# Macaron block: gated feed-forwards around a long-convolution and attention mixer

A Trainium2 kernel in Tile, and a series of changes to it. Each change is traced through the code, then its result is given.

The kernel runs a gated feed-forward, a mixer of gated long convolution and biased attention, and a second gated feed-forward, for 512 rows of width 1024. Python generators yield estimated TensorE ("P") and VectorE ("V") costs, and `Merge.run` interleaves them into one code order, by start time, then priority, then spawn number. Most matrix products split fp32 operands into F32R high and low parts and sum three matmuls in PSUM; `Weights` streams blocks through two `wr`, three `wh` and three `wl` slots. All PSUM tiles share the tag `ps` with eight slots, and each RMS normalisation but the last is a row scale applied when a product is evacuated, once `rstd` has fired its event. Data dependencies and slot releases are tracked per tile, so what the code must get right is the order in which tiles of a tag are first written against the reads that release them.

## The inputs

The reference program's inputs, by name, type and shape:

~~~text
x: float32 [1, 512, 1024]
ffn1_norm_g: float32 [1024]
ffn1_w_gate: float32 [1024, 2816]
ffn1_w_up: float32 [1024, 2816]
ffn1_w_down: float32 [2816, 1024]
mix_norm_g: float32 [1024]
w_in: float32 [1024, 3072]
hy_conv_w: float32 [3, 1536]
hy_conv_b: float32 [1536]
hy_filt_w1: float32 [33, 64]
hy_filt_b1: float32 [64]
hy_filt_w2: float32 [64, 64]
hy_filt_b2: float32 [64]
hy_filt_w3: float32 [64, 64]
hy_filt_b3: float32 [64]
hy_filt_w_out: float32 [64, 2048]
hy_filt_freq: float32 [64]
hy_filt_skip: float32 [2, 512]
hy_out_norm_g: float32 [512]
attn_out_norm_g: float32 [512]
w_out: float32 [1024, 1024]
ffn2_norm_g: float32 [1024]
ffn2_w_gate: float32 [1024, 2816]
ffn2_w_up: float32 [1024, 2816]
ffn2_w_down: float32 [2816, 1024]
final_norm_g: float32 [1024]
~~~

## The kernel

This version passes the check below.

~~~python
import math
from contextlib import ExitStack
import numpy as np
import concourse.bass as bass
import concourse.tile as tile
from concourse import mybir
from concourse.masks import make_identity
from concourse._compat import with_exitstack
F32 = mybir.dt.float32
F32R = mybir.dt.float32r
AF = mybir.ActivationFunctionType
ALU = mybir.AluOpType
PSUM = bass.MemoryType.PSUM
DRAM = bass.MemoryType.DRAM
P = 128
S = 512
D = 1024
DT = D // P
FF = 2816
FT = FF // P
HALF = FT // 2
C = 512
CT = C // P
HD = 64
NH = 8
EPS = 1e-6
BIG = 1e30
PAIRS = ((0, 2), (1, 3))
EMB = 33
FW = 64
CW = 256
NG1, NGM, NGH, NGA, NG2, NGF, NCW, NCB = 0, 8, 16, 20, 24, 32, 40, 76
NCOL = 88
WR, WB, HQ, SB, UC, ZB, X1B = 2, 3, 3, 3, 3, 3, 3
TWO_PI = 2.0 * math.pi
SLOW = 1.1
class Ctx:
    pass
class Event:
    t = None
class Merge:
    def __init__(self):
        self.clk = {"P": 0.0, "V": 0.0}
        self.live = []
        self.now = 0.0
        self.n = 0
    def spawn(self, gen, prio):
        self.n += 1
        s = [prio, self.n, gen, self.now, None]
        self.live.append(s)
        self._step(s)
    def fire(self, ev):
        ev.t = self.now
    def _step(self, s):
        s[4] = next(s[2], None)
        if s[4] is None:
            self.live.remove(s)
    def run(self):
        while self.live:
            best = None
            for s in list(self.live):
                req = s[4]
                while req is not None and req[0] == "W" and req[1].t is not None:
                    s[3] = self.now = max(s[3], req[1].t)
                    self._step(s)
                    req = s[4]
                if req is None or req[0] == "W":
                    continue
                key = (max(s[3], self.clk[req[0]]), s[0], s[1])
                if best is None or key < best[0]:
                    best = (key, s)
            if best is None:
                if not self.live:
                    break
                if any(s[4][0] != "W" or s[4][1].t is not None for s in self.live):
                    continue
                raise RuntimeError("streams wait for each other")
            (start, _, _), s = best
            req = s[4]
            cost = req[1] * (SLOW if req[0] == "V" else 1.0)
            self.clk[req[0]] = start + cost
            s[3] = self.now = start + cost + (req[2] if len(req) > 2 else 0.4)
            self._step(s)
def mm3(nc, ps, lhs, rhs, start, stop):
    (lh, ll), (rh, rl) = lhs, rhs
    nc.tensor.matmul(ps, lh, rh, start=start, stop=False)
    nc.tensor.matmul(ps, lh, rl, start=False, stop=False)
    nc.tensor.matmul(ps, ll, rh, start=False, stop=stop)
def wblk(w, i, n=P):
    return w[0][:, i * n:(i + 1) * n], w[1][:, i * n:(i + 1) * n]
class Weights:
    def __init__(self, g, srcs):
        self.g, self.srcs = g, srcs
        self.raw, self.hi, self.lo, self.i = {}, {}, {}, 0
    def load(self, i):
        if i < len(self.srcs) and i not in self.raw:
            self.raw[i] = self.g.wp.tile([P, 1024], F32, tag="wr", name="wr", bufs=WR)
            self.g.nc.sync.dma_start(self.raw[i], self.srcs[i])
    def high(self, i):
        if i < len(self.srcs) and i not in self.hi:
            self.load(i)
            self.hi[i] = self.g.wp.tile([P, 1024], F32R, tag="wh", name="wh", bufs=WB)
            self.g.nc.scalar.activation(self.hi[i], self.raw[i], AF.Copy)
    def low(self, i):
        if i < len(self.srcs) and i not in self.lo:
            self.high(i)
            self.lo[i] = self.g.wp.tile([P, 1024], F32R, tag="wl", name="wl", bufs=WB)
            self.g.nc.vector.tensor_tensor(out=self.lo[i], in0=self.raw[i],
                                           in1=self.hi[i].bitcast(F32), op=ALU.subtract)
    def take(self):
        i = self.i
        self.i += 1
        for j in range(i, i + WB - 1):
            self.low(j)
        self.high(i + WB - 1)
        return self.hi[i], self.lo[i]
    def tick(self):
        i = self.i
        yield "V", 1.15
        self.low(i + WB - 2)
        for j in range(i + WB - 1, i + WB - 1 + WR):
            self.load(j)
def gained(g, src, col):
    nc = g.nc
    hi = g.wp.tile([P, S], F32R, tag="xh", name="xh", bufs=DT)
    lo = g.wp.tile([P, S], F32R, tag="xl", name="xl", bufs=DT)
    sc = g.cols[:, col:col + 1]
    nc.scalar.activation(hi, src, AF.Copy, scale=sc)
    nc.vector.scalar_tensor_tensor(out=lo, in0=src, scalar=sc, in1=hi.bitcast(F32),
                                   op0=ALU.mult, op1=ALU.subtract)
    return hi, lo
class SumSq:
    def __init__(self, g):
        self.g, self.acc, self.last = g, None, None
    def add(self, src, last=False):
        g = self.g
        if self.acc is None:
            self.acc = g.wp.tile([P, S], F32, tag="ssq", name="ssq", bufs=2)
            g.nc.scalar.activation(self.acc, src, AF.Square)
            return
        sq = g.wp.tile([P, S], F32, tag="sq", name="sq", bufs=2)
        g.nc.scalar.activation(sq, src, AF.Square)
        if last:
            self.last = sq
        else:
            g.nc.gpsimd.tensor_tensor(out=self.acc, in0=self.acc, in1=sq, op=ALU.add)
    def rstd(self, n, lag, res, m=None, ev=None, keep=True):
        g, nc = self.g, self.g.nc
        yield "V", 0.0, lag
        yield "P", 1.7
        pc = psum(g, "pc")
        parts = [t for t in (self.acc, self.last) if t is not None]
        for b in range(4):
            for i, t in enumerate(parts):
                nc.tensor.matmul(pc[:, b:b + 1], t[:, b * P:(b + 1) * P], g.ones[:, 0:1],
                                 start=i == 0, stop=i == len(parts) - 1)
        yield "V", 0.7, 2.0
        std = g.wp.tile([P, 4], F32, tag="std", name="std", bufs=2)
        nc.scalar.activation(std, pc[:, 0:4], AF.Sqrt, bias=g.eps, scale=1.0 / n)
        rc = g.wp.tile([P, 4], F32, tag="rc", name="rc", bufs=2)
        nc.vector.reciprocal(rc, std)
        dg = g.wp.tile([P, S], F32, tag="sq", name="dg", bufs=2)
        for b in range(4):
            nc.vector.tensor_scalar_mul(dg[:, b * P:(b + 1) * P], g.ident, rc[:, b:b + 1])
        yield "P", 0.9
        pb = psum(g, "pb")
        nc.tensor.matmul(pb, g.ones, dg, start=True, stop=True)
        res["rc"], res["rb"] = rc, pb
        if keep:
            yield "V", 0.0, 0.9
            res["rb"] = g.wp.tile([P, S], F32, tag="rb", name="rb", bufs=2)
            nc.scalar.copy(res["rb"], pb)
        if ev is not None:
            m.fire(ev)
def psum(g, name):
    return g.ps.tile([P, S], F32, tag="ps", name=name)
def ffn(g, m, fp, xg, nrm, nev, done):
    nc = g.nc
    evs = {}
    def evac(ft, pg, pu, ev):
        yield "W", nev
        yield "V", 2.4, 1.0
        rb = nrm["rb"]
        z = fp.tile([P, S], F32, tag="z", name="z", bufs=2)
        u = fp.tile([P, S], F32, tag="u", name="u", bufs=2)
        nc.vector.tensor_tensor(out=z, in0=pg, in1=rb, op=ALU.mult)
        nc.scalar.activation(z, z, AF.Silu)
        nc.vector.tensor_tensor(out=u, in0=pu, in1=rb, op=ALU.mult)
        nc.vector.tensor_tensor(out=u, in0=u, in1=z, op=ALU.mult)
        hi = fp.tile([P, S], F32R, tag="gh", name="gh", bufs=HALF)
        lo = fp.tile([P, S], F32R, tag="gl", name="gl", bufs=HALF)
        nc.scalar.activation(hi, u, AF.Copy)
        nc.vector.tensor_tensor(out=lo, in0=u, in1=hi.bitcast(F32), op=ALU.subtract)
        gt[ft] = (hi, lo)
        m.fire(ev)
    def devac(d, ps, last):
        yield "V", 0.7
        nc.vector.scalar_tensor_tensor(out=g.x[d], in0=ps, scalar=0.5, in1=g.x[d],
                                       op0=ALU.mult, op1=ALU.add)
        if last:
            yield "V", 0.7, 1.0
            done(d)
    gt = {}
    for h in range(2):
        for f in range(HALF):
            pgu = []
            for _ in range(2):
                wc = g.w.take()
                ps = psum(g, "pgu")
                for k in range(DT):
                    if k == 3:
                        m.spawn(g.w.tick(), 0)
                    if k % 2 == 0:
                        yield "P", 1.3, 0.0
                    mm3(nc, ps, wblk(wc, k), xg[k], k == 0, k == DT - 1)
                pgu.append(ps)
            ev = evs[h, f] = Event()
            m.spawn(evac(f, *pgu, ev), 0)
        wc, used = None, 8
        for d in range(DT):
            ps = psum(g, "pd")
            for k in range(HALF):
                if used == 8:
                    wc, used = g.w.take(), 0
                if used == 3:
                    m.spawn(g.w.tick(), 0)
                if d == 0:
                    yield "W", evs[h, k]
                yield "P", 0.65, 0.0
                mm3(nc, ps, wblk(wc, used), gt[k], k == 0, k == HALF - 1)
                used += 1
            m.spawn(devac(d, ps, h == 1), 0)
def split_tab(g, pool, name, src):
    nc = g.nc
    raw = g.wp.tile([P, 1024], F32, tag="wr", name="tabraw", bufs=WR)
    nc.sync.dma_start(raw, src)
    hi = pool.tile([P, 1024], F32R, tag=name + "h", name=name + "h", bufs=1)
    lo = pool.tile([P, 1024], F32R, tag=name + "l", name=name + "l", bufs=1)
    nc.scalar.activation(hi, raw, AF.Copy)
    nc.vector.tensor_tensor(out=lo, in0=raw, in1=hi.bitcast(F32), op=ALU.subtract)
    return hi, lo
def sin_layer(g, pool, out, ps, n, b, fr):
    nc = g.nc
    a = pool.tile([P, S], F32, tag="ff", name="fa", bufs=1)
    t = pool.tile([P, S], F32, tag="dec", name="ft", bufs=1)
    nc.vector.tensor_scalar(out=a[:n], in0=ps[:n], scalar1=b, scalar2=fr, op0=ALU.add, op1=ALU.mult)
    magic = 12582912.0
    nc.vector.tensor_scalar(out=t[:n], in0=a[:n], scalar1=1.0 / TWO_PI, scalar2=magic,
                            op0=ALU.mult, op1=ALU.add)
    nc.vector.tensor_scalar_add(t[:n], t[:n], -magic)
    c1 = 6.28125
    c2 = float(np.float32(np.round((TWO_PI - c1) * 2.0 ** 21) / 2.0 ** 21))
    c3 = float(np.float32(TWO_PI - c1 - c2))
    for c in (c1, c2, c3):
        nc.vector.scalar_tensor_tensor(out=a[:n], in0=t[:n], scalar=-c, in1=a[:n],
                                       op0=ALU.mult, op1=ALU.add)
    nc.vector.tensor_scalar(out=a[:n], in0=a[:n], scalar1=3.1415925, scalar2=-3.1415925,
                            op0=ALU.min, op1=ALU.max)
    nc.scalar.activation(out[:n], a[:n], AF.Sin)
def filters(g, pool, tpool, a):
    nc = g.nc
    yield "V", 2.3, 6.0
    g.ftab = split_tab(g, tpool, "ftab", a["ftab"])
    g.itab = split_tab(g, tpool, "itab", a["itab"])
    fq = pool.tile([P, 4], F32, tag="fq", name="fq", bufs=1)
    nc.sync.dma_start(fq, a["fcol"])
    zt = pool.tile([P, S], F32, tag="fr", name="zt", bufs=1)
    nc.sync.dma_start(zt[:EMB], a["zpos"])
    w1 = pool.tile([P, FW], F32, tag="w1", name="w1", bufs=1)
    nc.sync.dma_start(w1[:EMB], a["fw1"])
    w2 = pool.tile([P, 3 * FW], F32, tag="w2", name="w2", bufs=1)
    nc.sync.dma_start(w2[:FW], a["fw23"])
    yield "P", 0.9
    ps = psum(g, "pf")
    nc.tensor.matmul(ps[:FW], w1[:EMB], zt[:EMB], start=True, stop=True)
    yield "V", 4.0, 6.0
    h1 = pool.tile([P, S], F32, tag="fr", name="h1", bufs=1)
    sin_layer(g, pool, h1, ps, FW, fq[:FW, 1:2], fq[:FW, 0:1])
    yield "P", 0.9
    ps = psum(g, "pf")
    nc.tensor.matmul(ps[:FW], w2[:FW, 0:FW], h1[:FW], start=True, stop=True)
    yield "V", 4.0, 6.0
    h2 = pool.tile([P, S], F32, tag="fr", name="h2", bufs=1)
    sin_layer(g, pool, h2, ps, FW, fq[:FW, 2:3], fq[:FW, 0:1])
    yield "P", 0.9
    ps = psum(g, "pf")
    nc.tensor.matmul(ps, w2[:FW, FW:3 * FW], h2[:FW], start=True, stop=True)
    yield "V", 4.0, 6.0
    h3 = pool.tile([P, S], F32, tag="fr", name="h3", bufs=1)
    sin_layer(g, pool, h3, ps, P, fq[:, 3:4], fq[:, 0:1])
    yield "V", 1.0, 2.0
    nc.vector.memset(h3[FW:P, 0:1], 0.0)
    hs = [pool.tile([P, S], F32R, tag=f"hd{i}", name=f"hd{i}", bufs=1) for i in range(4)]
    nc.scalar.activation(hs[0], h3, AF.Copy)
    nc.vector.tensor_tensor(out=hs[1], in0=h3, in1=hs[0].bitcast(F32), op=ALU.subtract)
    for i in range(2):
        nc.scalar.copy(hs[2 + i][0:FW], hs[i][0:FW].bitcast(F32))
        nc.scalar.mul(hs[2 + i][FW:P], hs[i][FW:P].bitcast(F32), -1.0)
    for o in range(2):
        wr = pool.tile([P, C], F32, tag="fr", name="fwr", bufs=1)
        nc.sync.dma_start(wr, a["fwo"][o])
        yield "V", 0.0, 4.0
        wh = pool.tile([P, C], F32R, tag="fwh", name="fwh", bufs=1)
        wl = pool.tile([P, C], F32R, tag="fwl", name="fwl", bufs=1)
        yield "V", 0.6, 1.0
        nc.scalar.activation(wh, wr, AF.Copy)
        nc.vector.tensor_tensor(out=wl, in0=wr, in1=wh.bitcast(F32), op=ALU.subtract)
        sk = pool.tile([P, C], F32, tag="fr", name="sk", bufs=1)
        nc.sync.dma_start(sk[0:1], a["skip"][:, o * C:(o + 1) * C])
        acc = {}
        for r in range(4):
            dec = pool.tile([P, C], F32, tag="dec", name="dec", bufs=1)
            nc.sync.dma_start(dec, a["decay"][r])
            for i in range(2):
                yield "P", 0.65
                ps = psum(g, "pf")
                b = slice(r * P, (r + 1) * P)
                mm3(nc, ps, (hs[2 * i][:, b], hs[2 * i + 1][:, b]), (wh, wl), True, True)
                yield "V", 1.2, 1.2
                f = pool.tile([P, C], F32, tag="ff", name="ff", bufs=1)
                nc.vector.tensor_tensor(out=f, in0=ps, in1=dec, op=ALU.mult)
                if r == 0 and i == 0:
                    nc.vector.scalar_tensor_tensor(out=f[0:1], in0=sk[0:1], scalar=1.0 / 512.0,
                                                   in1=f[0:1], op0=ALU.mult, op1=ALU.add)
                fh = pool.tile([P, C], F32R, tag="fh", name="fh", bufs=1)
                fl = pool.tile([P, C], F32R, tag="fl", name="fl", bufs=1)
                nc.scalar.activation(fh, f, AF.Copy)
                nc.vector.tensor_tensor(out=fl, in0=f, in1=fh.bitcast(F32), op=ALU.subtract)
                for ii in ((i,) if r % 2 == 0 else (i, 1 - i)):
                    yield "P", 0.65
                    ps = psum(g, "pf")
                    t = slice((2 * r + ii) * P, (2 * r + ii + 1) * P)
                    mm3(nc, ps, (g.ftab[0][:, t], g.ftab[1][:, t]), (fh, fl), True, True)
                    yield "V", 0.6
                    hp = lambda n: pool.tile([P, C], F32, tag="H", name="H" + n, bufs=8)
                    if r in (0, 1):
                        acc[r, i, ii] = hp("a")
                        nc.scalar.copy(acc[r, i, ii], ps)
                        continue
                    d = acc[r - 2, i, ii]
                    if i == ii:
                        s = acc[i, ii, r - 2, "s"] = hp("s") if r == 2 else d
                        nc.vector.tensor_tensor(out=s, in0=d, in1=ps, op=ALU.add)
                    if i != ii or r == 2:
                        nc.vector.tensor_tensor(out=d, in0=d, in1=ps, op=ALU.subtract)
        hd = g.hdram[o]
        def put(row, slot, src):
            for h in range(2):
                nc.sync.dma_start(hd[row, h][:, slot * CW:(slot + 1) * CW], src[:, h * CW:(h + 1) * CW])
        for i, row, slot, op, u, v in (
                (0, 0, 0, ALU.add, (0, 0, 0, "s"), (0, 0, 1, "s")),
                (1, 1, 1, ALU.add, (1, 1, 0, "s"), (1, 1, 1, "s")),
                (0, 0, 1, ALU.subtract, (0, 0, 0, "s"), (0, 0, 1, "s")),
                (1, 2, 1, ALU.subtract, (1, 1, 0, "s"), (1, 1, 1, "s")),
                (0, 3, 0, ALU.add, (0, 0, 0), (1, 0, 1)),
                (1, 4, 1, ALU.add, (0, 1, 1), (1, 1, 0)),
                (0, 3, 1, ALU.subtract, (0, 0, 0), (1, 0, 1)),
                (1, 4, 0, ALU.subtract, (1, 1, 0), (0, 1, 1))):
            yield "V", 0.6, 2.0
            ho = pool.tile([P, C], F32, tag=("ff", "dec")[i], name="ho", bufs=1)
            nc.vector.tensor_tensor(out=ho, in0=acc[u], in1=acc[v], op=op)
            put(row, slot, ho)
            if row in (1, 2):
                hn = pool.tile([P, C], F32, tag="hn", name="hn", bufs=1)
                nc.scalar.mul(hn, ho, -1.0)
                put(row, 0, hn)
def conv_tile(g, pool, ps, ft, out):
    nc = g.nc
    u = pool.tile([P, S], F32, tag="ur", name="ur", bufs=3)
    nc.vector.tensor_tensor(out=u, in0=ps, in1=g.nm["rb"], op=ALU.mult)
    w = [g.cols[:, NCW + 12 * i + ft:NCW + 12 * i + ft + 1] for i in range(3)]
    nc.scalar.activation(out, u, AF.Identity, scale=w[1], bias=g.cols[:, NCB + ft:NCB + ft + 1])
    for i, (o0, o1, u0) in ((0, (128, 512, 0)), (0, (1, 128, 384)),
                            (2, (0, 384, 128)), (2, (384, 511, 1))):
        nc.vector.scalar_tensor_tensor(out=out[:, o0:o1], in0=u[:, u0:u0 + o1 - o0], scalar=w[i],
                                       in1=out[:, o0:o1], op0=ALU.mult, op1=ALU.add)
def split_to(g, hi, lo, src):
    g.nc.scalar.activation(hi, src, AF.Copy)
    g.nc.vector.tensor_tensor(out=lo, in0=src, in1=hi.bitcast(F32), op=ALU.subtract)
def to_time(g, srcs, pr):
    ps = psum(g, "ptr")
    for rr in range(2):
        for c in range(2):
            b = PAIRS[pr][rr]
            g.nc.tensor.transpose(ps[:, rr * CW + c * P: rr * CW + (c + 1) * P],
                                  srcs[c][:, b * P:(b + 1) * P], g.ident)
    return ps
def spectrum(g, pool, z, hsrc, half, m, free, freed):
    nc, v = g.nc, g.nc.vector
    tt = lambda o, a, b, op: v.tensor_tensor(out=o, in0=a, in1=b, op=op)
    ADD, SUB, MUL = ALU.add, ALU.subtract, ALU.mult
    xt = lambda n: pool.tile([P, 2 * CW], F32, tag="X", name="X" + n, bufs=8)
    lo_, hi_ = slice(0, CW), slice(CW, 2 * CW)
    def fwd(r):
        zz = z[r % 2]
        b = slice((r // 2) * CW, (r // 2 + 1) * CW)
        ps = psum(g, "pfw")
        for i in range(2):
            t = slice((2 * r + i) * P, (2 * r + i + 1) * P)
            mm3(nc, ps[:, i * CW:(i + 1) * CW], (g.ftab[0][:, t], g.ftab[1][:, t]),
                (zz[0][:, b], zz[1][:, b]), True, True)
        return ps
    yield "P", 1.3
    p0, p2 = fwd(0), fwd(2)
    yield "W", free
    yield "V", 1.2
    d, s = xt("d"), xt("s")
    nc.scalar.copy(d, p0)
    tt(s, d, p2, ADD)
    tt(d, d, p2, SUB)
    yield "P", 1.3
    p1, p3 = fwd(1), fwd(3)
    yield "V", 1.3
    t, e = xt("t"), xt("e")
    nc.scalar.copy(t, p1)
    tt(e, t, p3, SUB)
    tt(t, t, p3, ADD)
    def hload(row):
        h = pool.tile([P, 2 * CW], F32, tag="hq", name="hq", bufs=HQ)
        nc.sync.dma_start(h, hsrc[row, half])
        return h
    v3 = lambda x: x.rearrange("p (i c) -> p i c", i=2)
    swap = lambda x: v3(x)[:, ::-1, :]
    h02 = hload(0)
    y = {}
    for q, op in ((0, ADD), (2, SUB)):
        hi = hload(1 + q // 2)
        yield "V", 2.4
        x = xt("x")
        tt(x, s, t, op)
        m1, m2 = xt("m1"), xt("m2")
        tt(v3(m1), v3(x), h02[:, (q // 2) * CW:(q // 2 + 1) * CW].unsqueeze(1).to_broadcast([P, 2, CW]), MUL)
        tt(v3(m2), swap(x), v3(hi), MUL)
        tt(m1, m1, m2, ADD)
        y[q] = m1
    ha, hb = hload(3), hload(4)
    yield "V", 1.2
    xa = xt("xa")
    tt(v3(xa), v3(d), swap(e), ADD)
    tt(v3(d), v3(d), swap(e), SUB)
    xb = d
    yield "V", 1.8
    m1, m2 = xt("m1"), xt("m2")
    tt(m1, xa, ha, MUL)
    tt(v3(m2), swap(xb), v3(hb), MUL)
    tt(m1, m1, m2, ADD)
    ya = m1
    yield "V", 1.8
    m1, m2 = xt("m1"), xt("m2")
    tt(v3(m1), v3(xb), swap(ha), MUL)
    tt(v3(m2), swap(xa), swap(hb), MUL)
    tt(m1, m1, m2, SUB)
    yb = m1
    yield "V", 1.2
    f, p = xt("f"), xt("p")
    tt(f, y[0], y[2], ADD)
    tt(p, ya, yb, ADD)
    def parts(a, b):
        out = []
        for op in (ADD, SUB):
            s = xt("so")
            tt(v3(s), v3(a), b, op)
            sh = pool.tile([P, 2 * CW], F32R, tag="Sh", name="Sh", bufs=SB)
            nc.scalar.activation(sh, s, AF.Copy)
            out.append((s, sh))
        yield "V", 1.2, 0.2
        res = []
        for s, sh in out:
            sl = pool.tile([P, 2 * CW], F32R, tag="Sl", name="Sl", bufs=SB)
            tt(sl, s, sh.bitcast(F32), SUB)
            res.append(tuple((sh[:, b], sl[:, b]) for b in (lo_, hi_)))
        return res
    yield "V", 1.2
    s0, s2 = yield from parts(f, v3(p))
    yield "S", 0, {0: s0, 2: s2}
    yield "V", 1.2
    tt(y[0], y[0], y[2], SUB)
    tt(ya, ya, yb, SUB)
    yield "V", 1.2
    s1, s3 = yield from parts(y[0], swap(ya))
    m.fire(freed)
    yield "S", 1, {1: s1, 3: s3}
def back(g, sp, pr):
    ps = psum(g, "pbk")
    for rr in range(2):
        r = PAIRS[pr][rr]
        for i in range(2):
            t = slice((2 * r + i) * P, (2 * r + i + 1) * P)
            mm3(g.nc, ps[:, rr * CW:(rr + 1) * CW], (g.itab[0][:, t], g.itab[1][:, t]),
                sp[r][i], i == 0, i == 1)
    return ps
class Mixer:
    def __init__(self, g, m, hp, mid, xg):
        self.g, self.m, self.hp, self.mid, self.xg = g, m, hp, mid, xg
        self.conv = {}
        self.nev = Event()
        self.cev = [Event() for _ in range(12)]
        self.zev = [[Event() for _ in range(2)] for _ in range(2)]
        self.x1ev = [Event() for _ in range(2)]
        self.z = [[None, None], [None, None]]
        self.x1 = [[None, None], [None, None]]
        self.yh = [None] * 4
        self.qk = {}
        self.v = [None] * 4
        self.ssh = SumSq(g)
        self.lock = [Event() for _ in range(5)]
        self.lock[0].t = 0.0
    def proj(self, fts):
        g, nc = self.g, self.g.nc
        for ft in fts:
            wc = g.w.take()
            ps = psum(g, "pp")
            for k in range(DT):
                if k == 3:
                    self.m.spawn(g.w.tick(), 0)
                if k % 2 == 0:
                    yield "P", 1.3, 0.0
                mm3(nc, ps, wblk(wc, k), self.xg[k], k == 0, k == DT - 1)
            self.m.spawn(self.evac(ft, ps), 2)
    def evac(self, ft, ps):
        g, nc = self.g, self.g.nc
        yield "W", self.nev
        if ft < 12:
            yield "V", 0.6, 1.0
            out = (self.hp.tile([P, S], F32, tag="uc", name="uc", bufs=UC) if ft < 8 else
                   self.mid.tile([P, S], F32, tag="yh", name="yh", bufs=4))
            yield "V", 1.6
            conv_tile(g, self.hp, ps, ft, out)
            self.conv[ft] = out
            self.m.fire(self.cev[ft])
            return
        yield "V", 0.65
        t = self.mid.tile([P, S], F32, tag="qk", name="qk", bufs=8)
        if ft < 16:
            nc.vector.scalar_tensor_tensor(out=t, in0=ps, scalar=-0.125, in1=g.nm["rb"],
                                           op0=ALU.mult, op1=ALU.mult)
        else:
            nc.vector.tensor_tensor(out=t, in0=ps, in1=g.nm["rb"], op=ALU.mult)
        self.qk[ft] = t
    def vproj(self):
        g, nc = self.g, self.g.nc
        pv = [psum(g, "pv") for _ in range(4)]
        for c in range(4):
            wc = g.w.take()
            for k in range(2):
                if k == 1:
                    self.m.spawn(g.w.tick(), 0)
                kt = 2 * c + k
                for b in range(4):
                    if b % 2 == 0:
                        yield "P", 1.3, 0.0
                    s = slice(b * P, (b + 1) * P)
                    mm3(nc, pv[b], (self.xg[kt][0][:, s], self.xg[kt][1][:, s]), wblk(wc, k, C),
                        kt == 0, kt == DT - 1)
        yield "W", self.nev
        for b in range(4):
            self.v[b] = self.mid.tile([P, S], F32, tag="v", name="v", bufs=4)
            nc.scalar.activation(self.v[b], pv[b], AF.Copy, scale=g.nm["rc"][:, b:b + 1])
    def gemms(self):
        yield from self.proj(range(0, 4))
        yield from self.proj(range(4, 8))
        yield from self.vproj()
        yield from self.proj(range(12, 20))
        yield from self.proj(range(8, 12))
    def times(self, half, first):
        g, hp = self.g, self.hp
        src = []
        for c in range(2):
            ft = (0 if first else 4) + 2 * half + c
            yield "W", self.cev[ft]
            src.append(self.conv[ft])
        for pr in range(2):
            yield "P", 0.9
            ps = to_time(g, src, pr)
            yield "V", 0.6
            if first:
                zh = hp.tile([P, S], F32R, tag="zh", name="zh", bufs=ZB)
                zl = hp.tile([P, S], F32R, tag="zl", name="zl", bufs=ZB)
                split_to(g, zh, zl, ps)
                self.z[half][pr] = (zh, zl)
                self.m.fire(self.zev[half][pr])
            else:
                t = hp.tile([P, S], F32, tag="x1", name="x1", bufs=X1B)
                g.nc.scalar.copy(t, ps)
                self.x1[half][pr] = t
        if not first:
            self.m.fire(self.x1ev[half])
    def chain(self, half):
        g, nc, hp = self.g, self.g.nc, self.hp
        yield "W", self.zev[half][0]
        yield "W", self.zev[half][1]
        zn = [None, None]
        for req in spectrum(g, hp, self.z[half], g.hdram[0], half, self.m,
                            self.lock[half], self.lock[half + 1]):
            if req[0] != "S":
                yield req
                continue
            _, pr, sp = req
            yield "P", 1.3
            ps = back(g, sp, pr)
            yield "W", self.x1ev[half]
            yield "V", 0.6
            f = hp.tile([P, S], F32, tag="ur", name="zf", bufs=3)
            nc.vector.tensor_tensor(out=f, in0=ps, in1=self.x1[half][pr], op=ALU.mult)
            yield "V", 0.6
            zh = hp.tile([P, S], F32R, tag="zh", name="zh", bufs=ZB)
            zl = hp.tile([P, S], F32R, tag="zl", name="zl", bufs=ZB)
            split_to(g, zh, zl, f)
            zn[pr] = (zh, zl)
        yt = [None, None]
        for req in spectrum(g, hp, zn, g.hdram[1], half, self.m,
                            self.lock[half + 2], self.lock[half + 3]):
            if req[0] != "S":
                yield req
                continue
            _, pr, sp = req
            yield "P", 1.3
            ps = back(g, sp, pr)
            yield "V", 0.1, 0.8
            yt[pr] = hp.tile([P, S], F32, tag="ur", name="yt", bufs=3)
            nc.scalar.copy(yt[pr], ps)
        for c in range(2):
            yield "W", self.cev[8 + 2 * half + c]
            yield "P", 0.9
            ps = psum(g, "pyt")
            for b in range(4):
                nc.tensor.transpose(
                    ps[:, b * P:(b + 1) * P],
                    yt[b % 2][:, (b // 2) * CW + c * P:(b // 2) * CW + (c + 1) * P], g.ident)
            yield "V", 0.6
            t = self.conv[8 + 2 * half + c]
            nc.vector.tensor_tensor(out=t, in0=ps, in1=t, op=ALU.mult)
            self.yh[2 * half + c] = t
            self.ssh.add(t)
class Attention:
    def __init__(self, g, m, vp, mid, mx, a):
        self.g, self.m, self.vp, self.mid, self.mx, self.a = g, m, vp, mid, mx, a
        self.ya = [None] * 4
        self.ssa = SumSq(g)
        self.vev, self.pev = Event(), [Event() for _ in range(4)]
        self.hev = [Event() for _ in range(NH)]
        self.tev = [Event() for _ in range(NH)]
        self.st = {}
    def prep_v(self):
        vp = self.vp
        self.vh, self.vl = [], []
        for b in range(4):
            yield "V", 0.6, 0.8
            vh = vp.tile([P, S], F32R, tag="uc" if b < 3 else "hq", name="vh", bufs=3)
            vl = vp.tile([P, S], F32R, tag="x1" if b < 3 else "hq", name="vl", bufs=3)
            split_to(self.g, vh, vl, self.mx.v[b])
            self.vh.append(vh)
            self.vl.append(vl)
        self.m.fire(self.vev)
    def prep_qk(self):
        nc, vp = self.g.nc, self.vp
        for pr in range(4):
            if pr > 0:
                yield "W", self.hev[2 * pr - 2]
            q, k = self.mx.qk[12 + pr], self.mx.qk[16 + pr]
            qs, kh, kl = ([vp.tile([P, S], F32R, tag="zl" if e else "zh", name=f"{n}{e}", bufs=ZB)
                           for e in range(2)] for n in ("qs", "kh", "kl"))
            for e in range(2):
                mm, o = slice(e * HD, (e + 1) * HD), slice((1 - e) * HD, (2 - e) * HD)
                yield "V", 1.2, 1.2
                nc.scalar.activation(qs[e][mm], q[mm], AF.Copy)
                nc.scalar.activation(kh[e][mm], k[mm], AF.Copy)
                nc.vector.tensor_tensor(out=qs[e][o], in0=q[mm], in1=qs[e][mm].bitcast(F32),
                                        op=ALU.subtract)
                nc.vector.tensor_tensor(out=kl[e][mm], in0=k[mm], in1=kh[e][mm].bitcast(F32),
                                        op=ALU.subtract)
                nc.gpsimd.dma_start(kh[e][o], kh[e][mm])
                nc.gpsimd.dma_start(kl[e][o], kl[e][mm])
            yield "V", 0.0, 3.0
            self.st[pr] = (qs, kh, kl)
            self.m.fire(self.pev[pr])
    def head(self, h):
        g, nc, vp, a = self.g, self.g.nc, self.vp, self.a
        pr, e = h // 2, h % 2
        if h > 1:
            yield "W", self.tev[h - 2]
        yield "W", self.pev[pr]
        qs, kh, kl = (t[e] for t in self.st[pr])
        pes, dgs = [None] * 4, vp.tile([P, S], F32, tag="ur", name="dga", bufs=3)
        left = [4]
        ev = Event()
        def soft(b, ps, pe):
            yield "V", 0.6, 1.0
            mn = vp.tile([P, 1], F32, tag="mn", name="mn", bufs=8)
            nc.vector.tensor_tensor_reduce(out=pe, in0=ps, in1=pe, scale=1.0, scalar=3e38,
                                           op0=ALU.add, op1=ALU.min, accum_out=mn)
            dn = vp.tile([P, 1], F32, tag="dn", name="dn", bufs=8)
            nc.scalar.activation(pe, pe, AF.Exp, bias=mn, scale=-1.0, accum_out=dn)
            yield "V", 0.25
            nc.vector.reciprocal(dn, dn)
            nc.vector.tensor_scalar_mul(dgs[:, b * P:(b + 1) * P], g.ident, dn)
            pes[b] = pe
            left[0] -= 1
            if left[0] == 0:
                self.m.fire(ev)
        tiles = [vp.tile([P, S], F32, tag="X", name="pe", bufs=8) for _ in range(4)]
        for b, pe in enumerate(tiles):
            nc.sync.dma_start(pe, a["negb"][h, b])
        yield "V", 0.0, 3.0
        for b, pe in enumerate(tiles):
            yield "P", 0.43, 0.0
            ps = psum(g, "pqk")
            lq = qs[:, b * P:(b + 1) * P]
            nc.tensor.matmul(ps, lq, kh, start=True, stop=False)
            nc.tensor.matmul(ps, lq, kl, start=False, stop=True)
            self.m.spawn(soft(b, ps, pe), h)
        self.m.fire(self.hev[h])
        yield "W", ev
        yield "W", self.vev
        po = psum(g, "po")
        def trans(j):
            ps = psum(g, "ppt")
            for b in range(4):
                nc.tensor.matmul(ps[:, b * P:(b + 1) * P], pes[b][:, j * P:(j + 1) * P],
                                 dgs[:, b * P:(b + 1) * P], start=True, stop=True)
            return ps
        for j in range(4):
            yield "P", 0.9
            ps = trans(j)
            if j == 3:
                self.m.fire(self.tev[h])
            yield "V", 0.6, 0.6
            th = vp.tile([P, S], F32R, tag="Sh", name="th", bufs=SB)
            tl = vp.tile([P, S], F32R, tag="Sl", name="tl", bufs=SB)
            split_to(g, th, tl, ps)
            yield "P", 0.65
            vs = slice(pr * P, (pr + 1) * P)
            mm3(nc, po, (self.vh[j][:, vs], self.vl[j][:, vs]), (th, tl), j == 0, j == 3)
        yield "V", 0.1, 0.8
        if e == 0:
            self.ya[pr] = self.mid.tile([P, S], F32, tag="qk", name="ya", bufs=8)
        t = self.ya[pr]
        mm = slice(e * HD, (e + 1) * HD)
        nc.scalar.copy(t[mm], po[mm])
        if e == 1:
            self.ssa.add(t, last=pr == 3)
            self.yag[pr] = gained(g, t, NGA + pr)
            self.m.fire(self.aev[pr])
    def out(self, done):
        g, m, vp = self.g, self.m, self.vp
        nc = g.nc
        self.yag, self.aev = [None] * 4, [Event() for _ in range(4)]
        yhg = []
        for i, t in enumerate(self.mx.yh):
            yield "V", 0.7
            yhg.append(gained(g, t, NGH + i))
        rh, ra, hev, aev = {}, {}, Event(), Event()
        m.spawn(self.mx.ssh.rstd(C, 1.0, rh, m, hev), 0)
        yield "W", hev
        def evac(d, ps, r, ev, last):
            yield "W", ev
            yield "V", 1.2
            t = vp.tile([P, S], F32, tag="hq", name="wt", bufs=HQ)
            nc.vector.tensor_tensor(out=t, in0=ps, in1=r["rb"], op=ALU.mult)
            nc.vector.tensor_tensor(out=g.x[d], in0=g.x[d], in1=t, op=ALU.add)
            if last:
                done(d)
        for part in range(2):
            yg, r, ev = (yhg, rh, hev) if part == 0 else (self.yag, ra, aev)
            for d in range(DT):
                if d % 2 == 0:
                    wc = g.w.take()
                else:
                    self.m.spawn(g.w.tick(), 0)
                ps = psum(g, "pw")
                for k in range(CT):
                    if part and d == 0:
                        yield "W", self.aev[k]
                    yield "P", 0.65, 0.0
                    mm3(nc, ps, wblk(wc, 4 * (d % 2) + k), yg[k], k == 0, k == CT - 1)
                if part and d == 0:
                    m.spawn(self.ssa.rstd(C, 1.0, ra, m, aev), 0)
                m.spawn(evac(d, ps, r, ev, part == 1), 0)
@with_exitstack
def body(ctx: ExitStack, tc: tile.TileContext, a: dict, out: bass.AP):
    nc = tc.nc
    g = Ctx()
    g.nc = nc
    pool = lambda n, **k: tc.tile_pool(name=n, bufs=1, **k)
    over = dict(reuse_waits="tile")
    g.ps = ctx.enter_context(tc.tile_pool(name="ps", bufs=8, space=PSUM))
    g.wp = ctx.enter_context(pool("wp"))
    dp = ctx.enter_context(pool("dp", space=DRAM))
    g.hdram = [dp.tile([5, 2, P, 2 * CW], F32, tag=f"hd{o}", name=f"hdram{o}") for o in range(2)]
    g.w = Weights(g, [w for n in "1" for w in ffn_weights(a, n)] + mixer_weights(a)
                  + [w for n in "2" for w in ffn_weights(a, n)])
    g.x = [g.wp.tile([P, S], F32, tag=f"x{d}", name=f"x{d}") for d in range(DT)]
    g.cols = g.wp.tile([P, NCOL], F32, tag="cols", name="cols")
    nc.scalar.dma_start(g.cols, a["cols"])
    g.w.load(0)
    for d in range(DT):
        (nc.scalar if d % 2 else nc.sync).dma_start(g.x[d], a["xT"][d])
    g.w.load(1)
    warm = g.wp.tile([P, 1], F32, tag="warm", name="warm")
    nc.gpsimd.memset(warm, 0.0)
    nc.scalar.activation(warm, warm, AF.Silu)
    g.ident = g.wp.tile([P, P], F32, tag="ident", name="ident")
    make_identity(nc, g.ident)
    g.ones = g.wp.tile([P, P], F32, tag="ones", name="ones")
    nc.vector.memset(g.ones, 1.0)
    g.eps = g.wp.tile([P, 1], F32, tag="eps", name="eps")
    nc.vector.memset(g.eps, EPS)
    right = ExitStack()
    tp = right.enter_context(pool("tp", side="right", **over))
    with pool("f1", **over) as fp, pool("fl", side="right", **over) as flp:
        xg, ss = [], SumSq(g)
        g.w.low(0)
        for d in range(DT):
            xg.append(gained(g, g.x[d], NG1 + d))
        m = Merge()
        n1, nev, ssm = {}, Event(), SumSq(g)
        def norm1():
            for d in range(DT):
                yield "V", 0.0, 1.2
                ss.add(g.x[d])
            yield from ss.rstd(D, 1.5, n1, m, nev)
        xgm = []
        def done1(d):
            ssm.add(g.x[d], last=d == DT - 1)
            xgm.append(gained(g, g.x[d], NGM + d))
        m.spawn(ffn(g, m, fp, xg, n1, nev, done1), 1)
        m.spawn(norm1(), 0)
        m.spawn(filters(g, flp, tp, a), 0.5)
        m.run()
    mid = right.enter_context(pool("mid", side="right", **over))
    with pool("m1", **over) as hp:
        mx = Mixer(g, m, hp, mid, xgm)
        gem = mx.gemms()
        m.spawn(gem, 5)
        g.nm = {}
        m.spawn(ssm.rstd(D, 3.0, g.nm, m, mx.nev), 0)
        for half in range(2):
            m.spawn(mx.times(half, True), 3)
            m.spawn(mx.chain(half), half)
            m.spawn(mx.times(half, False), 4)
        m.run()
        ss2 = SumSq(g)
        vp = hp
        at = Attention(g, m, vp, mid, mx, a)
        x2 = []
        def done(d):
            ss2.add(g.x[d], last=d == DT - 1)
            x2.append(gained(g, g.x[d], NG2 + d))
        m.spawn(at.prep_v(), 0)
        m.spawn(at.prep_qk(), 0)
        m.spawn(at.out(done), 20)
        for h in range(NH):
            m.spawn(at.head(h), h)
        m.run()
    right.close()
    with pool("f2", **over) as fp:
        ss3 = SumSq(g)
        n2, nev, n3 = {}, Event(), {}
        o = [None] * DT
        def done2(d):
            ss3.add(g.x[d], last=d == DT - 1)
            if d < DT - 1:
                nc.scalar.activation(g.x[d], g.x[d], AF.Copy, scale=g.cols[:, NGF + d:NGF + d + 1])
        m.spawn(ffn(g, m, fp, x2, n2, nev, done2), 1)
        m.spawn(ss2.rstd(D, 2.0, n2, m, nev), 0)
        m.run()
        m.spawn(ss3.rstd(D, 1.0, n3, keep=False), 0)
        m.run()
        for d in range(DT):
            o = fp.tile([P, S], F32, tag="z" if d % 2 else "u", name="o", bufs=2)
            if d < DT - 1:
                nc.vector.tensor_tensor(out=o, in0=g.x[d], in1=n3["rb"], op=ALU.mult)
            else:
                nc.vector.scalar_tensor_tensor(out=o, in0=g.x[d], scalar=g.cols[:, NGF + d:NGF + d + 1],
                                               in1=n3["rb"], op0=ALU.mult, op1=ALU.mult)
            (nc.sync if d % 2 else nc.scalar).dma_start(out[d], o)
def ffn_weights(a, n):
    for h in range(2):
        for f in range(h * HALF, (h + 1) * HALF):
            yield a[f"w{n}g"][f]
            yield a[f"w{n}u"][f]
        for c in range(HALF):
            yield a[f"w{n}d"][h * HALF + c]
def mixer_weights(a):
    win = lambda r: [a["win"][i] for i in r]
    return (win(range(0, 8)) + [a["winv"][c] for c in range(4)] + win(range(12, 20))
            + win(range(8, 12)) + [a["wout"][c] for c in range(8)])
def _order():
    return np.concatenate([np.arange(P) * 4 + r for r in range(4)])
def _constants():
    f = np.float32
    t = _order()
    k = np.arange(P)
    fwd = np.zeros((P, 8, P))
    inv = np.zeros((P, 8, P))
    for r in range(4):
        th = 2 * np.pi * ((2 * k[None, :] + 1) * (4 * np.arange(P)[:, None] + r) % 2048) / 2048
        fwd[:, 2 * r], fwd[:, 2 * r + 1] = np.cos(th), -np.sin(th)
        inv[:, 2 * r], inv[:, 2 * r + 1] = np.cos(th).T, -np.sin(th).T
    step = np.arange(S, dtype=f) / f(S - 1)
    lin = step.copy()
    lin[-1] = 1.0
    bands = (EMB - 1) // 2
    bs = np.arange(bands, dtype=f) / f(bands - 1)
    fr = f(1e-4) * (f(1.0) - bs) + f(bands - 1) * bs
    fr[-1] = bands - 1
    w = (f(2.0 * math.pi) * np.arange(S, dtype=f)) / f(S)
    ang = (fr[None, :] * w[:, None]).astype(f)
    z = np.concatenate([lin[:, None], np.cos(ang), -np.sin(ang)], axis=1).astype(f)
    lo, hi = math.log(1e-2) / 1.5, math.log(1e-2) / 0.3
    cs = np.arange(C, dtype=f) / f(C - 1)
    deltas = f(lo) * (f(1.0) - cs) + f(hi) * cs
    deltas[-1] = hi
    decay = np.exp(-lin[:, None] * np.abs(deltas)[None, :]).astype(f) / f(512.0)
    rel = np.abs(t[:, None] - t[None, :])
    mult = (rel <= 64) * 1 + ((rel % 4 == 0) & (rel <= 256)) * 1 + ((rel % 16 == 0) & (rel <= 1024)) * 1
    negb = np.empty((NH, S, S), f)
    for h in range(NH):
        slope = 2.0 ** (-8.0 * (h + 1) / NH)
        negb[h] = np.where(mult > 0, slope * rel - np.log(np.maximum(mult, 1)), BIG)
    return {
        "ftab": fwd.reshape(P, 8 * P).astype(f), "itab": inv.reshape(P, 8 * P).astype(f),
        "zpos": np.ascontiguousarray(z[t].T), "decay": decay[t].reshape(4, P, C),
        "negb": negb.reshape(NH, 4, P, S),
    }
def _layout(i):
    n = {k: np.asarray(v) for k, v in i.items()}
    t = _order()
    o = dict(_constants())
    o["xT"] = n["x"][0][t].T.reshape(DT, P, S)
    def stationary(w):
        k, m = w.shape
        return w.reshape(k // P, P, m // P, P).transpose(2, 1, 0, 3)
    def down(w):
        b = w.reshape(2, HALF, P, DT, P).transpose(0, 3, 1, 2, 4)
        b = b.reshape(2 * DT * HALF // 8, 8, P, P)
        return b.transpose(0, 2, 1, 3).reshape(-1, P, 1024)
    for f in ("1", "2"):
        o[f"w{f}g"] = stationary(n[f"ffn{f}_w_gate"]).reshape(FT, P, 1024)
        o[f"w{f}u"] = stationary(n[f"ffn{f}_w_up"]).reshape(FT, P, 1024)
        o[f"w{f}d"] = down(n[f"ffn{f}_w_down"])
    o["win"] = stationary(n["w_in"][:, :5 * C]).reshape(20, P, 1024)
    o["winv"] = n["w_in"][:, 5 * C:].reshape(4, 2, P, C).transpose(0, 2, 1, 3).reshape(4, P, 1024)
    wo = n["w_out"].reshape(2, CT, P, DT // 2, 2, P).transpose(0, 3, 2, 4, 1, 5)
    o["wout"] = wo.reshape(DT, P, 1024)
    col = lambda v: v.reshape(-1, P).T
    o["cols"] = np.concatenate(
        [col(n[k]) for k in ("ffn1_norm_g", "mix_norm_g", "hy_out_norm_g", "attn_out_norm_g",
                             "ffn2_norm_g", "final_norm_g")]
        + [col(n["hy_conv_w"][j]) for j in range(3)] + [col(n["hy_conv_b"])], axis=1)
    o["fcol"] = np.stack([np.concatenate([n[k], n[k]]) for k in
                          ("hy_filt_freq", "hy_filt_b1", "hy_filt_b2", "hy_filt_b3")], axis=1)
    o["fw1"] = n["hy_filt_w1"]
    o["fw23"] = np.concatenate([n["hy_filt_w2"], n["hy_filt_w3"], n["hy_filt_w3"]], axis=1)
    o["fwo"] = n["hy_filt_w_out"].reshape(FW, 2, 2, C).transpose(1, 2, 0, 3).reshape(2, P, C)
    o["skip"] = n["hy_filt_skip"].reshape(1, 2 * C)
    return {k: np.ascontiguousarray(v) for k, v in o.items()}
def kernel(**inputs):
    import concourse.bacc as bacc
    from concourse.bass_utils import run_bass_kernel_spmd
    arrays = _layout(inputs)
    nc = bacc.Bacc("TRN2", target_bir_lowering=False, num_devices=1)
    aps = {k: nc.dram_tensor(k, v.shape, mybir.dt.from_np(v.dtype), kind="ExternalInput").ap()
           for k, v in arrays.items()}
    out = nc.dram_tensor("out", (DT, P, S), F32, kind="ExternalOutput").ap()
    with tile.TileContext(nc) as tc:
        body(tc, aps, out)
    r = run_bass_kernel_spmd(nc, [arrays], core_ids=[0])
    got = np.asarray(r.results[0]["out"]).reshape(D, S).T
    y = np.empty((1, S, D), np.float32)
    y[0, _order()] = got
    return y
~~~

## The check

Each version is built for the chip and then run in the instruction-level simulator with its race detector on. The run must end, and the outputs must be finite and agree with the reference within bounds. A version can fail by a data race (a PSUM bank conflict among them), a semaphore race, a deadlock, NaN or inf, wrong values, a read of memory that it has not written, or a refusal by the build. The simulator fills memory that was never written with NaN and refuses most reads of bytes that still belong to an earlier tile. Tile gives a tile its slot at its first write; tiles of one tag take their slots in the order in which the code first writes them, while other ready work may be reordered; a deadlock over slots is found when the kernel is built.

## Change 1, to the kernel above

~~~diff
--- before.py
+++ after.py
@@ -825,8 +825,8 @@
             xgm.append(gained(g, g.x[d], NGM + d))
         m.spawn(ffn(g, m, fp, xg, n1, nev, done1), 1)
         m.spawn(norm1(), 0)
-        m.spawn(filters(g, flp, tp, a), 0.5)
-        m.run()
+        m.spawn(filters(g, flp, tp, a), 2)
+        m.run(); print("CLK",m.clk)
     mid = right.enter_context(pool("mid", side="right", **over))
     with pool("m1", **over) as hp:
         mx = Mixer(g, m, hp, mid, xgm)
@@ -838,7 +838,7 @@
             m.spawn(mx.times(half, True), 3)
             m.spawn(mx.chain(half), half)
             m.spawn(mx.times(half, False), 4)
-        m.run()
+        m.run(); print("CLK",m.clk)
         ss2 = SumSq(g)
         vp = hp
         at = Attention(g, m, vp, mid, mx, a)
~~~

The change moves the `filters` stream from priority 0.5 to 2, behind the `ffn` stream's 1, and prints `m.clk` after two runs. Two things are to be checked: whether `tabraw` and the weight blocks take the two `wr` slots in an order that lets each earlier holder be released, and whether `pf`, `pgu` and `pd` tiles share the eight `ps` slots without a cyclic wait.

`key = (max(s[3], self.clk[req[0]]), s[0], s[1])` uses priority only between equal starts. At start 0 `ffn` now goes before `filters` and emits k 0 and 1; `filters`, still at start 0, then emits both `split_tab` calls. `low(0)`, `low(1)` and `high(2)` have already been emitted, so only raw block 2 owes a reader. The first `tabraw` takes the other `wr` slot, its two readers follow at once, and the second reuses that slot. Later `tick` emits `low` of n+2 before loading n+3 and n+4, so two slots suffice.

In `ps`, `rstd` at priority 0 beats `ffn` on ties. Eight yields of 1.2, the lag and the steps of `rstd` fire `nev` after about 21 units; one `pgu` costs 5.2, so at most four `pgu`, `pc` and `pb` are open, six of eight. Afterwards `evac` and `devac`, at 0, win V ties. `filters` loses P ties to `ffn` and reads each `pf` before its next `psum`, adding one slot. No tile waits for a slot whose release needs a later tile.

Verdict: it passes the check.

Result: the version passed the check.

## Change 2, to the kernel above

~~~diff
--- before.py
+++ after.py
@@ -209,7 +209,8 @@
                 ps = psum(g, "pgu")
                 for k in range(DT):
                     if k == 3:
-                        m.spawn(g.w.tick(), 0)
+                        yield "V", 1.15, 0.0
+                        g.w.tick()
                     if k % 2 == 0:
                         yield "P", 1.3, 0.0
                     mm3(nc, ps, wblk(wc, k), xg[k], k == 0, k == DT - 1)
~~~

In the gate and up loop of `ffn`, the spawned `g.w.tick()` stream becomes a `yield "V", 1.15, 0.0` in the `ffn` generator followed by a bare call of `g.w.tick()`. Two things are to be checked: whether `take` alone writes every `raw`, `hi` and `lo` block before `mm3` reads it, and whether each reused `wr`, `wh` or `wl` slot's last reader is emitted before its next write.

`tick` contains `yield`, so the bare call builds a generator that nothing advances; it emits no instruction. `take` at index n calls `self.low(j)` for n and n+1, then `self.high(i + WB - 1)`, which with WB = 3 is block n+2. `low` calls `high` and `high` calls `load`. Both tiles of `return self.hi[i], self.lo[i]` are therefore written before the first `mm3` of the block, and tracked reads order the engines.

For `wr`, a load of n+2 by `take` follows `low(n+1)`, the last reader of raw n+1, so one older block at most is pending in two slots. `wh` n+2 needs the slot of n-1: its `low` and its eight `mm3` precede `take` n in the same generator. `wl` n+1 needs n-2, read earlier still. At `split_tab` only raw 2 is pending, so `tabraw` has a slot. The down loop's spawned `tick` emits `low` of n+2 before loading n+3 and n+4. The new V yield delays `ffn` against `rstd`, so no more `pgu` tiles pile up before `nev` than in the kernel above.

Verdict: it passes the check.

Result: the version passed the check.

## Change 3, on top of change 1

~~~diff
--- before.py
+++ after.py
@@ -750,8 +750,7 @@
             yield "V", 0.7
             yhg.append(gained(g, t, NGH + i))
         rh, ra, hev, aev = {}, {}, Event(), Event()
-        m.spawn(self.mx.ssh.rstd(C, 1.0, rh, m, hev), 0)
-        yield "W", hev
+        m.spawn(self.mx.ssh.rstd(C, 1.0, rh, m, hev), 20)
         def evac(d, ps, r, ev, last):
             yield "W", ev
             yield "V", 1.2
@@ -825,8 +824,8 @@
             xgm.append(gained(g, g.x[d], NGM + d))
         m.spawn(ffn(g, m, fp, xg, n1, nev, done1), 1)
         m.spawn(norm1(), 0)
-        m.spawn(filters(g, flp, tp, a), 2)
-        m.run(); print("CLK",m.clk)
+        m.spawn(filters(g, flp, tp, a), 0.5)
+        m.run()
     mid = right.enter_context(pool("mid", side="right", **over))
     with pool("m1", **over) as hp:
         mx = Mixer(g, m, hp, mid, xgm)
@@ -851,7 +850,7 @@
         m.spawn(at.out(done), 20)
         for h in range(NH):
             m.spawn(at.head(h), h)
-        m.run()
+        m.run(); print("CLK",m.clk)
     right.close()
     with pool("f2", **over) as fp:
         ss3 = SumSq(g)
@@ -863,9 +862,9 @@
                 nc.scalar.activation(g.x[d], g.x[d], AF.Copy, scale=g.cols[:, NGF + d:NGF + d + 1])
         m.spawn(ffn(g, m, fp, x2, n2, nev, done2), 1)
         m.spawn(ss2.rstd(D, 2.0, n2, m, nev), 0)
-        m.run()
+        m.run(); print("CLK",m.clk)
         m.spawn(ss3.rstd(D, 1.0, n3, keep=False), 0)
-        m.run()
+        m.run(); print("CLK",m.clk)
         for d in range(DT):
             o = fp.tile([P, S], F32, tag="z" if d % 2 else "u", name="o", bufs=2)
             if d < DT - 1:
~~~

The change restores `filters` to priority 0.5, spawns the `ssh.rstd` stream at priority 20, drops the `hev` wait in `Attention.out`, and rearranges clock prints. Two things are to be checked: whether `pc` and `pb` obtain `ps` slots without depending on `pw` tiles whose `evac` awaits `hev`, and whether every part-0 `evac` reads `r["rb"]` only after `rstd` has set it.

`out` spawns `rstd` and runs straight into part 0. Both streams have priority 20, and `out` has the smaller spawn number. Its `yield "P", 0.65, 0.0` leaves `s[3]` no later than the P clock, so it never starts after `rstd`'s `yield "P", 1.7` and wins every tie. Its next event wait is `yield "W", self.aev[k]` in part 1. All eight part-0 `pw` tiles are thus written before `pc`.

Each `evac` yields `"W", ev`, and `hev` fires after `res["rb"]` is set, so that read is in order. It also means that no `pw` slot is released until `pc` and `pb` have been written.

Heads 0 and 1 win P ties but pause for V, and `out` fills the gaps. Each open head keeps a `po` until the copy after j 3. With two `po` open, six `pw` fill the eight `ps` slots, and the next `ppt` finds none. The `po` tiles need further `ppt` tiles; the `pw` tiles need `rb`, from `pc`, which comes after all eight `pw`. Even without a `po`, eight `pw` would leave `pc` no slot. The heads' eight `pe` tiles keep every `X` slot, so head 2 stops too: a deadlock.

Verdict: it deadlocks.

Result: the version deadlocked.

~~~text
DeadlockException: Deadlock detected!
Tile pe_4872 (needed by I-4876, InstDMACopy from kernel.py::703) is waiting for a slot of tag 'X' of pool 'm1' (bufs=8); all of that tag's slots are held by pe_4595, pe_4596, pe_4597, pe_4598, pe_4604, pe_4605, pe_4606, pe_4607.
Tile qs0_4947 (needed by I-4956, InstActivation from kernel.py::666) is waiting for a slot of tag 'zh' of pool 'm1' (bufs=3); all of that tag's slots are held by kh0_4669, kl0_4671, qs0_4667.
Tile qs1_4948 (needed by I-4992, InstActivation from kernel.py::666) is waiting for a slot of tag 'zl' of pool 'm1' (bufs=3); all of that tag's slots are held by kh1_4670, kl1_4672, qs1_4668.
[cut]
~~~

## Change 4, on top of change 1

~~~diff
--- before.py
+++ after.py
@@ -230,6 +230,7 @@
                 mm3(nc, ps, wblk(wc, used), gt[k], k == 0, k == HALF - 1)
                 used += 1
             m.spawn(devac(d, ps, h == 1), 0)
+            print("ffn down",h,d,m.clk)
 def split_tab(g, pool, name, src):
     nc = g.nc
     raw = g.wp.tile([P, 1024], F32, tag="wr", name="tabraw", bufs=WR)
@@ -297,6 +298,7 @@
         nc.scalar.copy(hs[2 + i][0:FW], hs[i][0:FW].bitcast(F32))
         nc.scalar.mul(hs[2 + i][FW:P], hs[i][FW:P].bitcast(F32), -1.0)
     for o in range(2):
+        print("FILT",o,g.m.clk,g.m.now)
         wr = pool.tile([P, C], F32, tag="fr", name="fwr", bufs=1)
         nc.sync.dma_start(wr, a["fwo"][o])
         yield "V", 0.0, 4.0
@@ -750,8 +752,7 @@
             yield "V", 0.7
             yhg.append(gained(g, t, NGH + i))
         rh, ra, hev, aev = {}, {}, Event(), Event()
-        m.spawn(self.mx.ssh.rstd(C, 1.0, rh, m, hev), 0)
-        yield "W", hev
+        m.spawn(self.mx.ssh.rstd(C, 1.0, rh, m, hev), 20)
         def evac(d, ps, r, ev, last):
             yield "W", ev
             yield "V", 1.2
@@ -812,7 +813,7 @@
         g.w.low(0)
         for d in range(DT):
             xg.append(gained(g, g.x[d], NG1 + d))
-        m = Merge()
+        m = g.m = Merge()
         n1, nev, ssm = {}, Event(), SumSq(g)
         def norm1():
             for d in range(DT):
@@ -851,7 +852,7 @@
         m.spawn(at.out(done), 20)
         for h in range(NH):
             m.spawn(at.head(h), h)
-        m.run()
+        m.run(); print("CLK",m.clk)
     right.close()
     with pool("f2", **over) as fp:
         ss3 = SumSq(g)
@@ -863,9 +864,9 @@
                 nc.scalar.activation(g.x[d], g.x[d], AF.Copy, scale=g.cols[:, NGF + d:NGF + d + 1])
         m.spawn(ffn(g, m, fp, x2, n2, nev, done2), 1)
         m.spawn(ss2.rstd(D, 2.0, n2, m, nev), 0)
-        m.run()
+        m.run(); print("CLK",m.clk)
         m.spawn(ss3.rstd(D, 1.0, n3, keep=False), 0)
-        m.run()
+        m.run(); print("CLK",m.clk)
         for d in range(DT):
             o = fp.tile([P, S], F32, tag="z" if d % 2 else "u", name="o", bufs=2)
             if d < DT - 1:
~~~

The change spawns `ssh.rstd` at priority 20 without the `hev` wait in `Attention.out`, stores the `Merge` as `g.m`, and adds progress prints, leaving `filters` at priority 2. Two things are to be checked: whether `g.m` is bound before `filters` reads its `clk` and `now`, and whether the first writes of `pw`, `pc` and `pb` follow an order in which the eight `ps` slots always free up.

`m = g.m = Merge()` runs before `m.spawn(filters(g, flp, tp, a), 2)`, and `__init__` sets `clk` and `now`. The "FILT" line runs later inside that stream; "ffn down" uses the generator's own `m`, `h` and `d`. All names are bound, and a print yields nothing.

A `[P, S]` F32 tile is 2 KiB per partition, one bank on the Trainium skill's PSUM page, so `ps` is eight banks. `rstd` and `out` both have priority 20, but `out` was spawned first. Its P yields add 0.0, so it is ready whenever P is free and wins each tie against `yield "P", 1.7`. Part 0 writes its eight `pw` before `pc`, and each of their `evac` streams waits for `hev`, which follows `pc` and `pb`. Even eight `pw` alone would leave `pc` no slot.

Meanwhile heads 0 and 1 each hold a `po` and still owe transposes. With two `po` open, six `pw` fill the eight slots; the next `ppt` waits. `po` cannot finish without it, `pw` cannot be read without `rb`, and `pc` comes behind it. With `pe` unreleased, head 2's `X` tiles wait as well. Nothing can move.

Verdict: it deadlocks.

Result: the version deadlocked.

~~~text
DeadlockException: Deadlock detected!
Tile pe_4872 (needed by I-4876, InstDMACopy from kernel.py::705) is waiting for a slot of tag 'X' of pool 'm1' (bufs=8); all of that tag's slots are held by pe_4595, pe_4596, pe_4597, pe_4598, pe_4604, pe_4605, pe_4606, pe_4607.
Tile qs0_4947 (needed by I-4956, InstActivation from kernel.py::668) is waiting for a slot of tag 'zh' of pool 'm1' (bufs=3); all of that tag's slots are held by kh0_4669, kl0_4671, qs0_4667.
Tile qs1_4948 (needed by I-4992, InstActivation from kernel.py::668) is waiting for a slot of tag 'zl' of pool 'm1' (bufs=3); all of that tag's slots are held by kh1_4670, kl1_4672, qs1_4668.
[cut]
~~~
